# Start-up and tail rescheduling of the trunk kernel: PE warm-up matmuls, first-chunk loads on the ACT queue, a split first gate/up step, and a reworked final norm output

A Trainium2 kernel in raw Bass, reviewed for correctness before it was run.

## The reference

~~~python
import math
import jax, jax.numpy as jnp
from jax import lax
import numpy as np
D_MODEL = 1024
BATCH = 1
SEQ = 256
DEPTH = 4
HEAD_DIM = 128
N_HEADS = D_MODEL // HEAD_DIM
N_DIFF_HEADS = D_MODEL // (2 * HEAD_DIM)
D_FF = 2816
ROPE_THETA = 500000.0
ROT_DIM = HEAD_DIM // 4
Q_BLOCK = 128
N_MIXERS = 3
EPS = 1e-6
NEG = -1e30
SB_NEG = -1e4
N_SB = (DEPTH + 2) // 3
N_DIFF = (DEPTH + 1) // 3
N_FOX = DEPTH // 3
kernel_name = "hybrid_sb_diff_fox_macaron"
F32 = jnp.float32
def rms_norm(x, g):
    xf = x.astype(F32)
    y = xf * lax.rsqrt(jnp.mean(xf * xf, axis=-1, keepdims=True) + EPS)
    return (y * g.astype(F32)).astype(x.dtype)
def swiglu(x, w_gate, w_up, w_down):
    return (jax.nn.silu(x @ w_gate) * (x @ w_up)) @ w_down
def partial_rope(x, pos):
    half = ROT_DIM // 2
    inv = ROPE_THETA ** (-jnp.arange(half, dtype=F32) * 2.0 / ROT_DIM)
    ang = pos.astype(F32)[:, None] * inv[None, :]
    cos = jnp.cos(ang)[None, :, None, :]
    sin = jnp.sin(ang)[None, :, None, :]
    xr = x[..., :ROT_DIM].astype(F32)
    x1, x2 = xr[..., :half], xr[..., half:]
    rot = jnp.concatenate([x1 * cos - x2 * sin, x2 * cos + x1 * sin], axis=-1).astype(x.dtype)
    return jnp.concatenate([rot, x[..., ROT_DIM:]], axis=-1)
def to_heads(t, n_heads):
    B, S, W = t.shape
    return t.reshape(B, S, n_heads, W // n_heads).transpose(0, 2, 1, 3)
def from_heads(t):
    B, H, S, d = t.shape
    return t.transpose(0, 2, 1, 3).reshape(B, S, H * d)
def block_mask(i, n_keys, strict):
    qpos = i * Q_BLOCK + jnp.arange(Q_BLOCK)
    kpos = jnp.arange(n_keys)
    if strict:
        return kpos[None, :] < qpos[:, None]
    return kpos[None, :] <= qpos[:, None]
def rev_excl_cumsum(a, n_kb):
    a4 = a.reshape(*a.shape[:-1], n_kb, Q_BLOCK)
    ar = jnp.arange(Q_BLOCK)
    upper = (ar[None, :] > ar[:, None]).astype(F32)
    within = jnp.einsum('...nc,dc->...nd', a4, upper)
    br = jnp.arange(n_kb)
    upper_b = (br[None, :] > br[:, None]).astype(F32)
    later_blocks = jnp.einsum('...n,mn->...m', jnp.sum(a4, axis=-1), upper_b)
    return (within + later_blocks[..., None]).reshape(a.shape)
def stick_breaking_attention(q, k, v):
    S = q.shape[2]
    scale = HEAD_DIM ** -0.5
    outs = []
    for i in range(S // Q_BLOCK):
        n_keys = (i + 1) * Q_BLOCK
        qb = q[:, :, i * Q_BLOCK:n_keys]
        z = jnp.einsum('bhqd,bhkd->bhqk', qb, k[:, :, :n_keys], preferred_element_type=F32) * scale
        z = jnp.where(block_mask(i, n_keys, strict=True), z, SB_NEG)
        log_one_minus = jax.nn.log_sigmoid(-z)
        w = jnp.exp(z + log_one_minus + rev_excl_cumsum(log_one_minus, i + 1))
        outs.append(jnp.einsum('bhqk,bhkd->bhqd', w.astype(v.dtype), v[:, :, :n_keys]))
    return jnp.concatenate(outs, axis=2)
def differential_attention(q, k, v, lam):
    B, H2, S, _ = q.shape
    Hd = H2 // 2
    scale = HEAD_DIM ** -0.5
    outs = []
    for i in range(S // Q_BLOCK):
        n_keys = (i + 1) * Q_BLOCK
        qb = q[:, :, i * Q_BLOCK:n_keys]
        s = jnp.einsum('bhqd,bhkd->bhqk', qb, k[:, :, :n_keys], preferred_element_type=F32) * scale
        s = jnp.where(block_mask(i, n_keys, strict=False), s, NEG)
        p = jax.nn.softmax(s, axis=-1).reshape(B, Hd, 2, Q_BLOCK, n_keys)
        a = p[:, :, 0] - lam * p[:, :, 1]
        outs.append(jnp.einsum('bhqk,bhkd->bhqd', a.astype(v.dtype), v[:, :, :n_keys]))
    return jnp.concatenate(outs, axis=2)
def forgetting_attention(q, k, v, log_f):
    S = q.shape[2]
    scale = HEAD_DIM ** -0.5
    c = jnp.cumsum(log_f.astype(F32), axis=-1)
    outs = []
    for i in range(S // Q_BLOCK):
        n_keys = (i + 1) * Q_BLOCK
        qb = q[:, :, i * Q_BLOCK:n_keys]
        s = jnp.einsum('bhqd,bhkd->bhqk', qb, k[:, :, :n_keys], preferred_element_type=F32) * scale
        s = s + c[:, :, i * Q_BLOCK:n_keys, None] - c[:, :, None, :n_keys]
        s = jnp.where(block_mask(i, n_keys, strict=False), s, NEG)
        p = jax.nn.softmax(s, axis=-1)
        outs.append(jnp.einsum('bhqk,bhkd->bhqd', p.astype(v.dtype), v[:, :, :n_keys]))
    return jnp.concatenate(outs, axis=2)
def setup_inputs(seed: int = 0) -> dict:
    key = jax.random.key(seed)
    ks = jax.random.split(key, 13)
    D, F = D_MODEL, D_FF
    x = jax.random.normal(ks[0], (BATCH, SEQ, D), F32)
    norm_g = 1.0 + 0.02 * jax.random.normal(ks[1], (DEPTH, 3, D), F32)
    final_g = 1.0 + 0.02 * jax.random.normal(ks[2], (D,), F32)
    ffn_w_gate = jax.random.normal(ks[3], (DEPTH, 2, D, F), F32) * D ** -0.5
    ffn_w_up = jax.random.normal(ks[4], (DEPTH, 2, D, F), F32) * D ** -0.5
    ffn_w_down = jax.random.normal(ks[5], (DEPTH, 2, F, D), F32) * F ** -0.5
    w_qkv = jax.random.normal(ks[6], (DEPTH, D, 3 * D), F32) * D ** -0.5
    w_o = jax.random.normal(ks[7], (DEPTH, D, D), F32) * D ** -0.5
    diff_lambda = 0.1 * jax.random.normal(ks[8], (N_DIFF, 4, HEAD_DIM), F32)
    diff_subln_g = 1.0 + 0.02 * jax.random.normal(ks[9], (N_DIFF, 2 * HEAD_DIM), F32)
    fox_w_f = jax.random.normal(ks[10], (N_FOX, D, N_HEADS), F32) * 0.5 * D ** -0.5
    fox_b_f = 2.0 + 0.1 * jax.random.normal(ks[11], (N_FOX, N_HEADS), F32)
    return {"x": x, "norm_g": norm_g, "final_g": final_g,
            "ffn_w_gate": ffn_w_gate, "ffn_w_up": ffn_w_up, "ffn_w_down": ffn_w_down,
            "w_qkv": w_qkv, "w_o": w_o,
            "diff_lambda": diff_lambda, "diff_subln_g": diff_subln_g,
            "fox_w_f": fox_w_f, "fox_b_f": fox_b_f}
def reference(x, norm_g, final_g, ffn_w_gate, ffn_w_up, ffn_w_down, w_qkv, w_o,
              diff_lambda, diff_subln_g, fox_w_f, fox_b_f):
    S = x.shape[1]
    pos = jnp.arange(S)
    for i in range(DEPTH):
        kind = i % N_MIXERS
        j = i // N_MIXERS
        x = x + 0.5 * swiglu(rms_norm(x, norm_g[i, 0]), ffn_w_gate[i, 0], ffn_w_up[i, 0], ffn_w_down[i, 0])
        h = rms_norm(x, norm_g[i, 1])
        q, k, v = jnp.split(h @ w_qkv[i], 3, axis=-1)
        if kind == 0:
            mix = from_heads(stick_breaking_attention(
                to_heads(q, N_HEADS), to_heads(k, N_HEADS), to_heads(v, N_HEADS)))
        elif kind == 1:
            B_, S_, _ = q.shape
            qh = partial_rope(q.reshape(B_, S_, 2 * N_DIFF_HEADS, HEAD_DIM), pos).transpose(0, 2, 1, 3)
            kh = partial_rope(k.reshape(B_, S_, 2 * N_DIFF_HEADS, HEAD_DIM), pos).transpose(0, 2, 1, 3)
            vh = to_heads(v, N_DIFF_HEADS)
            lam_init = 0.8 - 0.6 * math.exp(-0.3 * i)
            lp = diff_lambda[j].astype(F32)
            lam = jnp.exp(jnp.sum(lp[0] * lp[1])) - jnp.exp(jnp.sum(lp[2] * lp[3])) + lam_init
            o = differential_attention(qh, kh, vh, lam)
            o = rms_norm(o, diff_subln_g[j]) * (1.0 - lam_init)
            mix = from_heads(o)
        else:
            log_f = jax.nn.log_sigmoid((h @ fox_w_f[j] + fox_b_f[j]).astype(F32))
            mix = from_heads(forgetting_attention(
                to_heads(q, N_HEADS), to_heads(k, N_HEADS), to_heads(v, N_HEADS),
                log_f.transpose(0, 2, 1)))
        x = x + mix @ w_o[i]
        x = x + 0.5 * swiglu(rms_norm(x, norm_g[i, 2]), ffn_w_gate[i, 1], ffn_w_up[i, 1], ffn_w_down[i, 1])
    return rms_norm(x, final_g)
_drawn_inputs = setup_inputs
def setup_inputs(seed=0):
    import zlib
    import numpy as np
    out = dict(_drawn_inputs(seed))
    spreads = {}
    factors = {'final_g': 7.805, 'diff_subln_g': 14.876, 'fox_b_f': 31.064, 'fox_w_f': 8.0}
    for name, (base, spread) in spreads.items():
        noise = np.random.default_rng([zlib.crc32(name.encode()), seed]).standard_normal(out[name].shape)
        drawn = base * np.exp(spread * noise) if base else spread * noise
        out[name] = __import__('jax').numpy.asarray(drawn.astype(out[name].dtype))
    for name, factor in factors.items():
        out[name] = (out[name] * factor).astype(out[name].dtype)
    return out
~~~

## The kernel before

This version passed the check below.

Parts that the change does not touch are left out, as marked.

~~~python
import math
from contextlib import ExitStack
import numpy as np
import concourse.bass as bass
from concourse import mybir
F32 = mybir.dt.float32
F32R = mybir.dt.float32r
ALU = mybir.AluOpType
ACT = mybir.ActivationFunctionType
AX_X = mybir.AxisListType.X
P = 128
D, T, FF, DEPTH = 1024, 256, 2816, 4
HD = 128
DT = D // P
TB = T // P
COLS = 256
CHUNK = DT * COLS
HALF = CHUNK // 2
UNITS = FF // COLS
PAIRS = D // COLS
FFN_CHUNKS = 3 * UNITS
ATT_CHUNKS = 4 * PAIRS
CHUNKS = DEPTH * (2 * FFN_CHUNKS + ATT_CHUNKS)
NORMS = 3 * DEPTH + 1
V_BANK = 2, 3, 2, 0
BANKS = 4
HALF_D = D // 2
FIRST_KS = DT // 2
PEELED = 4
RAW = 3
RING = 6
SCALE = HD ** -0.5
EPS = 1e-6
NEG = -1e30
TRI = T + P
ROWS = slice(0, P), slice(P, TRI)
STICK, DIFF, FOX = range(3)
KINDS = [i % 3 for i in range(DEPTH)]
ROT = 32
LAM_INIT = 0.8 - 0.6 * math.exp(-0.3 * KINDS.index(DIFF))
C_ONES, C_IDENT, C_LATER, C_CUM = 0, 128, 256, 384
C_STRICT_T, C_CAUSAL, C_COS, C_SIN, C_ROT = 640, 1024, 1408, 1664, 1920
C_END = 1952
ATT_ORDER = ([("v", 0), ("v", 1), ("q", 0), ("k", 0), ("v", 2), ("v", 3), ("q", 1), ("k", 1)]
             + [x for j in range(2, PAIRS) for x in (("q", j), ("k", j), ("o", j - 2))]
             + [("o", PAIRS - 2), ("o", PAIRS - 1)])
FFN_ORDER = ([("top", 0), ("bottom", 0)]
# ... lines 48 to 81 left out
def trunk(nc, stream, x_in, gains, consts, lam_in, subln_in, wf_in, bf_in, final_in, out):
    with ExitStack() as ctx:
        def sb(name, shape, dt=F32):
            return ctx.enter_context(nc.sbuf_tensor(name, shape, dt))
        def sem(name):
            return ctx.enter_context(nc.semaphore(name))
# ... lines 88 to 98 left out
        k_t = sb("k_t", [P, 2, T])
        w_t = sb("w_t", [P, 2, TRI])
        cst = sb("cst", [P, C_END])
        gain = sb("gain", [P, NORMS, DT])
        r_row = sb("r_row", [P, T])
        r_diag = sb("r_diag", [P, T])
        sums = sb("sums", [P, 2, TB])
        final_gain = sb("final_gain", [P, D])
        mean = sb("mean", [P, TB])
        r_col = sb("r_col", [P, TB])
        half_neg = sb("half_neg", [P, TB])
        warm = sb("warm", [P, 1])
        row_max = sb("row_max", [P, 2, TB])
        neg_max = sb("neg_max", [P, 2, TB])
        row_sum = sb("row_sum", [P, 2, TB])
        row_inv = sb("row_inv", [P, 2, TB])
        lam_q = sb("lam_q", [P, 4])
        lam_p = sb("lam_p", [P, 2])
        lam_e = sb("lam_e", [P, 2])
        lam = sb("lam", [P, 2])
        subln = sb("subln", [P, 2])
        subln_s = sb("subln_s", [P, 2])
        wf = sb("wf", [P, DT, 8])
        bf = sb("bf", [P, 8])
        fg = sb("fg", [P, 4, TB, 8])
        cum_col = sb("cum_col", [P, TB, 8])
        acc = ctx.enter_context(nc.psum_tensor("acc", [P, 4, 512], F32))
        work = ctx.enter_context(nc.psum_tensor("work", [P, 4, 512], F32))
# ... lines 127 to 151 left out
        mixed_psum = sem("mixed_psum")
        logw_ready = sem("logw_ready")
        w_ready = sem("w_ready")
        pv_psum = sem("pv_psum")
        raw_half_loaded, hi_half_ready, lo_half_ready = sem("raw_half_loaded"), sem("hi_half_ready"), sem("lo_half_ready")
        osq_ready, ovar_psum, ovar_ready, or_ready, on_ready = (
            sem("osq_ready"), sem("ovar_psum"), sem("ovar_ready"), sem("or_ready"), sem("on_ready"))
        mix_hi_ready, mix_ready = sem("mix_hi_ready"), sem("mix_ready")
        lam_in_ready, lam_psum, lam_exp, lam_ready = sem("lam_prod"), sem("lam_psum"), sem("lam_exp"), sem("lam_ready")
        f_psum, f_ready, f_ln, logf_ready = sem("f_psum"), sem("f_ready"), sem("f_ln"), sem("logf_ready")
        cum_psum, lf_wide_ready, bias_psum, bias_ready = (
            sem("cum_psum"), sem("lf_wide_ready"), sem("bias_psum"), sem("bias_ready"))
        const_ready = sem("const_ready")
        dve_step, act_step = sem("dve_step"), sem("act_step")
        y_ready, stored = sem("y_ready"), sem("stored")
        ones = cst[:, C_ONES:C_ONES + P]
        ident = cst[:, C_IDENT:C_IDENT + P]
        later = cst[:, C_LATER:C_LATER + P]
        cum = cst[:, C_CUM:C_CUM + 2 * P]
        strict_t = cst[:, C_STRICT_T:C_STRICT_T + TRI]
        causal = cst[:, C_CAUSAL:C_CAUSAL + TRI]
        cos = cst[0:ROT, C_COS:C_COS + T]
        sin = cst[0:ROT, C_SIN:C_SIN + T]
        rot = cst[0:ROT, C_ROT:C_ROT + ROT]
        xg_hi, xg_lo = xg[:, 0], xg[:, 1]
        wide_flat = wide[:].rearrange("p a b -> p (a b)")
        squares = [wide_flat[:, (BANKS + i) * HALF_D:(BANKS + i + 1) * HALF_D] for i in range(2)]
        attn = work[:, 2:4, 0:TRI]
        s_a, s_b, s_c = (scratch[:, i, :].rearrange("p (h c) -> p h c", h=2) for i in range(3))
        head_out = scratch[:, 3, 0:2 * T]
        silu_sb = [scratch[:, 2, tb * COLS:(tb + 1) * COLS] for tb in range(TB)]
        h_sb = [[scratch[:, i, tb * COLS:(tb + 1) * COLS] for tb in range(TB)] for i in range(2)]
        lf_wide = scratch[:].rearrange("p a b -> p (a b)")[:, 0:8 * T].rearrange("p (h b n) -> p h b n", h=8, b=TB)
        both = lambda a: a.unsqueeze(1).broadcast_to([a.shape[0], 2, a.shape[1]])
        flat = lambda a: a.rearrange("p a b -> p (a b)")
        halves = lambda ap: ap.rearrange("p (h t) -> p h t", h=2)
        def proj(w, c):
            return w[:, c % RING, :].rearrange("p (k n) -> p k n", k=DT)
        def down(w, c):
            return w[:, c % RING, :].rearrange("p (k n) -> p k n", k=2)
        def x_part(bank):
            return x[:, bank % TB, bank // TB * HALF_D:(bank // TB + 1) * HALF_D]
        def turned(bank):
            return acc[:, bank, :].rearrange("p (d t) -> p d t", d=FIRST_KS)
        def turned_gained(bank):
            return wide_flat[:, bank * HALF_D:(bank + 1) * HALF_D].rearrange("p (d t) -> p d t", d=FIRST_KS)
        def xg_part(part, bank):
            return part[:, bank // TB * FIRST_KS:(bank // TB + 1) * FIRST_KS, bank % TB * P:(bank % TB + 1) * P]
        def banks_of(n):
            return (0, 2, 1, 3) if n == NORMS - 1 else (0, 1, 2, 3)
        def unit_bank(u, tb):
            return work[:, u % 2 * TB + tb, :]
        def wide_chunk(w, c):
            return w[:, c % RING, :].rearrange("p (k n) -> p k n", k=FIRST_KS)
        def ffn_steps(run, c0):
# ... lines 207 to 212 left out
        def slot_free(eng, c, turn=0):
# ... lines 214 to 218 left out
            if (what, j) in (("down", UNITS - 1), ("o", PAIRS - 1)):
                eng.wait_ge(acc_ready, BANKS * (n + 1))
            elif what == "top":
                eng.wait_ge(top_used, no * UNITS + j + 1 + turn * 2)
            elif what == "bottom":
                eng.wait_ge(gu_psum, (no * UNITS + j) * TB + 2 + turn * 4)
            elif what == "down":
                eng.wait_ge(down_used, no * (UNITS - 1) + j + 1 + turn * 2)
            elif what == "v":
                eng.wait_ge(v_psum, layer * PAIRS + j // 2 * 2 + 2)
            elif what == "o":
                eng.wait_ge(out_used, layer * (PAIRS - 1) + j + 1)
            else:
                eng.wait_ge(qk_psum, 2 * (layer * PAIRS + j) + (what == "k") + 1)
        block = ctx.enter_context(nc.Block())
        @block.sync
        def _(sp):
            def load(c, chunk):
                sp.dma_start(raw[:, c % RAW, :], stream[chunk]).then_inc(raw_loaded[c % RAW], 16)
            sp.dma_start(cst[:, 0:C_LATER], consts[:, 0:C_LATER]).then_inc(ones_loaded, 16)
            sp.dma_start(gain[:], gains).then_inc(gain_loaded, 16)
            for half in range(2):
                cols = slice(half * HALF_D, (half + 1) * HALF_D)
                sp.dma_start(x[:, :, cols], x_in[:, :, cols]).then_inc(x_loaded[half], 16)
                part = slice(half * HALF, (half + 1) * HALF)
                sp.dma_start(raw[:, 0, part], stream[0, :, part]).then_inc(raw_loaded[0] if half else raw_half_loaded, 16)
            for c in range(1, RAW):
                load(c, c)
            for c in range(RAW, PEELED * RAW):
                sp.wait_ge(lo_ready, c - RAW + 1)
                load(c, c)
            for tile, source in ((cst[:, C_LATER:], consts[:, C_LATER:]), (lam_q[:], lam_in), (subln[:], subln_in),
                                 (wf[:], wf_in), (bf[:], bf_in), (final_gain[:], final_in)):
                sp.dma_start(tile, source).then_inc(const_loaded, 16)
            rounds = CHUNKS // RAW - PEELED
            with sp.Fori(0, rounds) as turn:
                for k in range(RAW):
                    sp.wait_ge(lo_ready, turn * RAW + ((PEELED - 1) * RAW + k + 1))
                    load(RAW + k, turn * RAW + (PEELED * RAW + k))
            for c in range((rounds + PEELED) * RAW, CHUNKS):
                sp.wait_ge(lo_ready, c - RAW + 1)
                load(c, c)
            for i, bank in enumerate(banks_of(NORMS - 1)):
                cols = slice(bank // TB * HALF_D, (bank // TB + 1) * HALF_D)
                sp.wait_ge(y_ready, i + 1)
                sp.dma_start(out[:, bank % TB, cols], x_part(bank)).then_inc(stored, 16)
            sp.wait_ge(stored, 16 * BANKS)
        @block.gpsimd
        def _(pool):
            nc.gpsimd.memset(half_neg[:], -0.5).then_inc(const_ready, 1)
            pool.wait_ge(const_ready, 1)
            for n in range(NORMS - 1):
                pool.wait_ge(mean_ready, n + 1)
                nc.gpsimd.tensor_tensor(r_col[:], mean[:], half_neg[:], ALU.pow).then_inc(r_col_ready, 1)
            for tb in range(TB):
                pool.wait_ge(mean_ready, NORMS + tb)
                nc.gpsimd.tensor_tensor(r_col[:, tb:tb + 1], mean[:, tb:tb + 1], half_neg[:, tb:tb + 1],
                                        ALU.pow).then_inc(r_col_ready, 1)
        @block.scalar
        def _(act):
            split = [0]
            own = [0]
            def own_step():
                own[0] += 1
                act.wait_ge(act_step, own[0])
            def hi(c, turn=0):
                act.wait_ge(raw_loaded[c % RAW], 16 * (c // RAW + 1) + turn * (16 * RING // RAW))
                slot_free(act, c, turn)
                nc.scalar.activation(w_hi[:, c % RING, :], raw[:, c % RAW, :], ACT.Copy).then_inc(hi_ready, 1)
            def first_hi(half):
                if half == 0:
                    act.wait_ge(raw_half_loaded, 16)
                    nc.scalar.activation(w_hi[:, 0, 0:HALF], raw[:, 0, 0:HALF], ACT.Copy).then_inc(hi_half_ready, 1)
                else:
                    act.wait_ge(raw_loaded[0], 16)
                    nc.scalar.activation(w_hi[:, 0, HALF:], raw[:, 0, HALF:], ACT.Copy).then_inc(hi_ready, 1)
                    split[0] = 1
            def split_to(c):
# ... lines 297 to 299 left out
            def ffn(layer, n, c0, _, f):
                split_to(c0 + 4)
                def hidden_hi(u, turn):
                    act.wait_ge(h_psum, u + 1 + turn * 2)
                    nc.scalar.activation(m_hi[:, u % 2 * 2:u % 2 * 2 + 2, :], halves(unit_bank(u, 0)),
                                         ACT.Copy).then_inc(h_hi_ready, 1)
                def step(s, c, turn):
# ... lines 307 to 316 left out
                    if s == 0:
                        act.wait_ge(r_col_ready, n + 1)
                    for tb in range(TB):
                        act.wait_ge(gu_psum, u * TB + tb + 1 + turn * 4)
                        nc.scalar.activation(silu_sb[tb], unit_bank(u, tb)[:, 0:COLS], ACT.Silu,
                                             scale=r_col[:, tb:tb + 1]).then_inc(silu_ready, 1)
                    split_next(2)
                for turns, body in ffn_steps(step, c0):
# ... lines 325 to 329 left out
            def attention(layer, n, c0, _, kind):
                first = layer * PAIRS
                kind = KINDS[layer]
                def values(j):
                    split_to(c0 + ATT_ORDER.index(("v", j)) + 3)
                    act.wait_ge(v_psum, first + j + 1)
                    if j == 0:
                        act.wait_ge(r_col_ready, n + 1)
                    half, tb = j // TB, j % TB
                    nc.scalar.activation(v[:, tb, half * HALF_D:(half + 1) * HALF_D], work[:, V_BANK[j], :],
                                         ACT.Identity, scale=r_col[:, tb:tb + 1]).then_inc(v_ready, 1)
                values(0)
                values(1)
                if layer == 0:
                    act.wait_ge(lam_psum, 1)
                    nc.scalar.activation(lam_e[:], work[:, 3, 0:2], ACT.Exp).then_inc(lam_exp, 1)
                if kind == FOX:
                    act.wait_ge(f_ready, 1)
                    nc.scalar.activation(fg[:, 1], fg[:, 0], ACT.Abs).then_inc(act_step, 1)
                    own_step()
                    nc.scalar.activation(fg[:, 1], fg[:, 1], ACT.Exp, scale=-1.0).then_inc(act_step, 1)
                    own_step()
                    nc.scalar.activation(fg[:, 2], fg[:, 1], ACT.Ln, bias=1.0).then_inc(f_ln, 1)
                values(2)
                values(3)
                def weights(b):
                    if kind == STICK:
                        act.wait_ge(logw_ready, KINDS[:layer].count(STICK) * PAIRS + b - first + 1)
                        nc.scalar.activation(w_t[:], s_b, ACT.Exp).then_inc(w_ready, 1)
                    else:
                        maps = 1 if kind == DIFF else 2
                        act.wait_ge(mixed_psum, b + 1)
                        nc.scalar.activation(w_t[:, 0:maps], attn[:, 0:maps], ACT.Copy).then_inc(w_ready, 1)
                def mix(b):
                    act.wait_ge(pv_psum, b + 1)
                    slot = 2 * (b % 2)
                    if kind != DIFF:
# ... lines 367 to 369 left out
                    nc.scalar.activation(head_out, work[:, 0, :], ACT.Copy)
                    nc.scalar.activation(scratch[:, 2, 0:2 * T], work[:, 0, :], ACT.Square).then_inc(osq_ready, 1)
                def sub_norm(b):
                    act.wait_ge(ovar_ready, b - first + 1)
                    nc.scalar.activation(scratch[:, 2, 0:T], scratch[:, 2, 0:T], ACT.Ln).then_inc(act_step, 1)
                    own_step()
                    nc.scalar.activation(scratch[:, 2, 0:T], scratch[:, 2, 0:T], ACT.Exp, scale=-0.5).then_inc(or_ready, 1)
                def sub_norm_split(b):
                    slot = 2 * (b % 2)
                    act.wait_ge(on_ready, b - first + 1)
                    for h in range(2):
                        ins = nc.scalar.activation(m_hi[:, slot + h, :], head_out[:, h * T:(h + 1) * T],
                                                   ACT.Identity, scale=subln_s[:, h:h + 1])
                    ins.then_inc(mix_hi_ready, 1)
                def exponentials(a):
                    act.wait_ge(scores_ready, a + 1)
                    if kind == STICK:
                        nc.scalar.activation(s_b, s_a, ACT.Abs).then_inc(act_step, 1)
                        own_step()
                        nc.scalar.activation(s_b, s_b, ACT.Exp, scale=-1.0).then_inc(act_step, 1)
                        own_step()
                        nc.scalar.activation(s_c, s_b, ACT.Ln, bias=1.0).then_inc(exp_ready, 1)
# ... lines 392 to 416 left out
            def square_sum(n, i):
                bank = banks_of(n)[i]
                if n:
                    act.wait_ge(x_updated, BANKS * (n - 1) + i + 1)
                if n or i >= 2:
                    act.wait_ge(squares_ready, BANKS * n + i - 1)
                nc.scalar.activation(squares[i % 2], x_part(bank), ACT.Square, scale=D ** -0.5,
                                     accum_out=sums[:, bank // TB, bank % TB:bank % TB + 1]).then_inc(squares_ready, 1)
            def gained_hi(n, bank):
                act.wait_ge(turned_ready, BANKS * n + bank + 1)
                nc.scalar.activation(xg_part(xg_hi, bank), turned_gained(bank), ACT.Copy).then_inc(xg_hi_ready, 1)
            def next_input(n):
                if n == 0:
                    for half in range(2):
                        for bank in (2 * half, 2 * half + 1):
                            gained_hi(0, bank)
                        first_hi(half)
                    split_to(1)
                    for bank in range(BANKS):
                        square_sum(0, bank)
                elif n < NORMS - 1:
                    square_sum(n, 0)
                    square_sum(n, 1)
                    gained_hi(n, 0)
                    square_sum(n, 2)
                    gained_hi(n, 1)
                    square_sum(n, 3)
                    gained_hi(n, 2)
                    gained_hi(n, 3)
                else:
                    for i in range(BANKS):
                        square_sum(n, i)
            act.wait_ge(gain_loaded, 16)
            nc.scalar.activation(warm[:], gain[:, 0, 0:1], ACT.Copy)
            next_input(0)
            for phase in phases():
                (attention if phase[3] else ffn)(*phase)
                next_input(phase[1] + 1)
        @block.vector
        def _(dve):
            split = [0]
            own = [0]
            def done(ins):
                own[0] += 1
                ins.then_inc(dve_step, 1)
                dve.wait_ge(dve_step, own[0])
            def lo(c, turn=0):
                dve.wait_ge(hi_ready, c + 1 + turn * RING)
                nc.vector.tensor_tensor(w_lo[:, c % RING, :], raw[:, c % RAW, :], w_hi[:, c % RING, :].bitcast(F32),
                                        ALU.subtract).then_inc(lo_ready, 1)
            def first_lo(half):
                if half == 0:
                    dve.wait_ge(hi_half_ready, 1)
                    nc.vector.tensor_tensor(w_lo[:, 0, 0:HALF], raw[:, 0, 0:HALF], w_hi[:, 0, 0:HALF].bitcast(F32),
                                            ALU.subtract).then_inc(lo_half_ready, 1)
                else:
                    dve.wait_ge(hi_ready, 1)
                    nc.vector.tensor_tensor(w_lo[:, 0, HALF:], raw[:, 0, HALF:], w_hi[:, 0, HALF:].bitcast(F32),
                                            ALU.subtract).then_inc(lo_ready, 1)
                    split[0] = 1
            def split_to(c):
# ... lines 478 to 480 left out
            def norm_mean(n):
                dve.wait_ge(squares_ready, BANKS * (n + 1))
                nc.vector.scalar_tensor_tensor(out=mean[:], in0=sums[:, 0, :], scalar=EPS, in1=sums[:, 1, :],
                                               op0=ALU.add, op1=ALU.add).then_inc(mean_ready, 1)
            def norm_diag(n):
                dve.wait_ge(r_col_ready, n + 1)
                for tb in range(TB):
                    ins = nc.vector.tensor_scalar(r_diag[:, tb * P:(tb + 1) * P], ident, r_col[:, tb:tb + 1], None,
# ... lines 489 to 493 left out
            def ffn(layer, n, c0, _, f):
# ... lines 495 to 502 left out
                def step(s, c, turn):
# ... lines 504 to 513 left out
                    if s == 0:
                        dve.wait_ge(r_col_ready, n + 1)
                    for tb in range(TB):
                        dve.wait_ge(silu_ready, u * TB + tb + 1 + turn * 4)
                        nc.vector.scalar_tensor_tensor(out=h_sb[u % 2][tb], in0=unit_bank(u, tb)[:, COLS:2 * COLS],
                                                       scalar=r_col[:, tb:tb + 1], in1=silu_sb[tb], op0=ALU.mult,
                                                       op1=ALU.mult).then_inc(h_ready, 1)
                    split_next(2)
                for turns, body in ffn_steps(step, c0):
# ... lines 523 to 527 left out
            def attention(layer, n, c0, _, kind):
# ... lines 529 to 538 left out
                if layer == 0:
                    lp = lam_q[:].rearrange("p (a b) -> p a b", b=2)
                    nc.vector.tensor_tensor(lam_p[:], lp[:, :, 0], lp[:, :, 1], ALU.mult).then_inc(lam_in_ready, 1)
                if kind == DIFF:
                    nc.vector.tensor_scalar(subln_s[:], subln[:], 1.0 - LAM_INIT, None, ALU.mult)
# ... lines 544 to 566 left out
                def forget_bias():
# ... lines 568 to 575 left out
                    dve.wait_ge(bias_ready, PAIRS)
                def scale_qk(dst, bank, count, scale):
                    dve.wait_ge(qk_psum, count)
                    nc.vector.scalar_tensor_tensor(out=dst[:], in0=halves(work[:, bank, :]), scalar=scale,
                                                   in1=both(r_row[:]), op0=ALU.mult,
                                                   op1=ALU.mult).then_inc(rope_in if kind == DIFF else qk_ready, 1)
                def rotate(dst, bank, k):
                    turned = wide[0:ROT, 0:2, 0:T]
# ... lines 584 to 600 left out
                def sub_norm(b):
                    dve.wait_ge(or_ready, b - first + 1)
                    nc.vector.tensor_tensor(halves(head_out), halves(head_out), both(scratch[:, 2, 0:T]),
                                            ALU.mult).then_inc(on_ready, 1)
                def sub_norm_split(b):
                    slot = 2 * (b % 2)
# ... lines 607 to 613 left out
                def mask(a):
# ... lines 615 to 630 left out
                    done(ins)
                    nc.vector.tensor_scalar(neg_max[:], row_max[:], -1.0, None, ALU.mult).then_inc(scores_ready, 1)
                def normalise(a):
                    dve.wait_ge(exp_ready, a + 1)
# ... lines 635 to 705 left out
                split_to(c0 + ATT_CHUNKS + 1)
            def update(n, i, scale):
                bank = banks_of(n)[i]
                dve.wait_ge(acc_ready, BANKS * (n - 1) + i + 1)
                nc.vector.scalar_tensor_tensor(out=x_part(bank), in0=acc[:, bank, :], scalar=scale, in1=x_part(bank),
                                               op0=ALU.mult, op1=ALU.add).then_inc(x_updated, 1)
            def gained(n, bank):
                by_row = gain[:, n, bank // TB * FIRST_KS:(bank // TB + 1) * FIRST_KS]
                dve.wait_ge(turned_psum, BANKS * n + bank + 1)
                nc.vector.tensor_tensor(turned_gained(bank), turned(bank),
                                        by_row.unsqueeze(2).broadcast_to([P, FIRST_KS, P]),
                                        ALU.mult).then_inc(turned_ready, 1)
            def gained_lo(n, bank):
                dve.wait_ge(xg_hi_ready, BANKS * n + bank + 1)
                nc.vector.tensor_tensor(xg_part(xg_lo, bank), turned_gained(bank), xg_part(xg_hi, bank).bitcast(F32),
                                        ALU.subtract).then_inc(xg_ready, 1)
            def next_input(n, scale):
                if n == 0:
                    for half in range(2):
                        gained(0, 2 * half)
                        gained(0, 2 * half + 1)
                        gained_lo(0, 2 * half)
                        gained_lo(0, 2 * half + 1)
                        first_lo(half)
                    split_to(1)
                elif n < NORMS - 1:
                    update(n, 0, scale)
                    update(n, 1, scale)
                    gained(n, 0)
                    update(n, 2, scale)
                    gained(n, 1)
                    gained_lo(n, 0)
                    update(n, 3, scale)
                    gained_lo(n, 1)
                    gained(n, 2)
                    gained_lo(n, 2)
                    gained(n, 3)
                    gained_lo(n, 3)
                else:
                    update(n, 0, scale)
                    update(n, 1, scale)
                    final_mean(0)
                    update(n, 2, scale)
                    final_output(0)
                    update(n, 3, scale)
                    final_mean(1)
                    final_output(1)
            def final_mean(tb):
                dve.wait_ge(squares_ready, BANKS * (NORMS - 1) + 2 * tb + 2)
                nc.vector.scalar_tensor_tensor(out=mean[:, tb:tb + 1], in0=sums[:, 0, tb:tb + 1], scalar=EPS,
                                               in1=sums[:, 1, tb:tb + 1], op0=ALU.add,
                                               op1=ALU.add).then_inc(mean_ready, 1)
            def final_output(tb):
                dve.wait_ge(r_col_ready, NORMS + tb)
                for half in range(2):
                    part = x_part(TB * half + tb)
                    nc.vector.scalar_tensor_tensor(out=part, in0=part, scalar=r_col[:, tb:tb + 1],
                                                   in1=final_gain[:, half * HALF_D:(half + 1) * HALF_D],
                                                   op0=ALU.mult, op1=ALU.mult).then_inc(y_ready, 1)
            dve.wait_ge(gain_loaded, 16)
            next_input(0, 1.0)
            for phase in phases():
                (attention if phase[3] else ffn)(*phase)
                next_input(phase[1] + 1, 1.0 if phase[3] else 0.5)
        @block.tensor
        def _(pe):
            def product(dst, a_hi, a_lo, b_hi, b_lo, start, stop, skip=False):
                nc.tensor.matmul(dst, a_hi, b_hi, start=start, stop=False, skip_group_check=skip)
                nc.tensor.matmul(dst, a_hi, b_lo, start=False, stop=False, skip_group_check=skip)
                return nc.tensor.matmul(dst, a_lo, b_hi, start=False, stop=stop, skip_group_check=skip)
            def project(dst, c, col, row_of=None):
# ... lines 777 to 794 left out
            def contract_last(c, slot, n):
                for i, bank in enumerate(banks_of(n)):
                    contract_bank(c, slot, bank, False, True).then_inc(acc_ready, 1)
                    if 0 < i < BANKS - 1 and n < NORMS - 1:
                        turn_part(n, i - 1)
            def turn_part(n, bank):
                if n:
                    pe.wait_ge(x_updated, BANKS * (n - 1) + bank + 1)
                elif bank % TB == 0:
                    pe.wait_ge(x_loaded[bank // TB], 16)
# ... lines 805 to 807 left out
            def norm_row(n):
                pe.wait_ge(r_diag_ready, n // 3 + 1)
                nc.tensor.matmul(acc[:, 1, 0:T], ones, r_diag[:], start=True, stop=True).then_inc(r_row_psum, 1)
            def ffn(layer, n, c0, _, f):
                def gate_up(u, tb, c, ks):
                    tokens = slice(tb * P, (tb + 1) * P)
                    for k in ks:
                        ins = product(unit_bank(u, tb), xg_hi[:, k, tokens], xg_lo[:, k, tokens],
                                      wide_chunk(w_hi, c)[:, k % FIRST_KS, :], wide_chunk(w_lo, c)[:, k % FIRST_KS, :],
                                      start=k == 0, stop=k == DT - 1)
                    return ins
                top, bottom = range(FIRST_KS), range(FIRST_KS, DT)
                def very_first_step(u):
                    pe.wait_ge(ones_loaded, 16)
                    turn_part(0, 0)
                    turn_part(0, 1)
                    pe.wait_ge(lo_half_ready, 1)
                    for tb in range(TB):
                        pe.wait_ge(xg_ready, tb + 1)
                        gate_up(u, tb, c0, (0, 1))
                    turn_part(0, 2)
                    turn_part(0, 3)
                    pe.wait_ge(lo_ready, 1)
                    gate_up(u, 0, c0, (2, 3))
                    gate_up(u, 1, c0, (2, 3)).then_inc(top_used, 1)
                def first_step(u):
                    turn_part(n, 2)
                    pe.wait_ge(lo_ready, c0 + 1)
                    pe.wait_ge(xg_ready, BANKS * n + 1)
                    gate_up(u, 0, c0, top)
                    turn_part(n, 3)
                    pe.wait_ge(xg_ready, BANKS * n + 2)
                    gate_up(u, 1, c0, top).then_inc(top_used, 1)
                def step(s, c, turn):
                    u = f * UNITS + s
                    if s == 0:
                        first_step(u) if n else very_first_step(u)
                    else:
                        pe.wait_ge(lo_ready, c + 1 + turn * RING)
                        gate_up(u, 0, c, top)
                        gate_up(u, 1, c, top).then_inc(top_used, 1)
                        hidden(u - 1, turn)
                    pe.wait_ge(lo_ready, c + 2 + turn * RING)
                    for tb in range(TB):
                        if s == 0:
                            pe.wait_ge(xg_ready, BANKS * n + 3 + tb)
                        gate_up(u, tb, c + 1, bottom).then_inc(gu_psum, 1)
                    if s == UNITS - 1:
                        unit_down(s - 1, c + 2, turn, (0, 1))
# ... lines 857 to 867 left out
                def unit_down(s, c, turn, banks=(0, 1, 2, 3)):
                    u = f * UNITS + s
                    if banks[0] == 0:
                        pe.wait_ge(lo_ready, c + 1 + turn * RING)
                        pe.wait_ge(h_split, u + 1 + turn * 2)
                    return contract_pair(c, u % 2 * 2, s == 0, banks)
                def last_down():
                    u, c = f * UNITS + UNITS - 1, c0 + FFN_CHUNKS - 1
                    pe.wait_ge(lo_ready, c + 1)
                    pe.wait_ge(h_split, u + 1)
                    contract_last(c, u % 2 * 2, n + 1)
# ... lines 879 to 882 left out
            def attention(layer, n, c0, _, kind):
# ... lines 884 to 887 left out
                def values(js):
                    half = js[0] // 2
                    for part in range(2):
                        c = c0 + ATT_ORDER.index(("v", 2 * half + part))
                        pe.wait_ge(lo_ready, c + 1)
                        for j in js:
                            tokens = slice(j % TB * P, (j % TB + 1) * P)
                            if half == 0:
                                pe.wait_ge(xg_ready, BANKS * n + TB * part + j + 1)
                            for k in range(part * FIRST_KS, (part + 1) * FIRST_KS):
                                ins = product(work[:, V_BANK[j], :], xg_hi[:, k, tokens], xg_lo[:, k, tokens],
# ... lines 899 to 904 left out
                def lambda_sums():
                    pe.wait_ge(lam_in_ready, 1)
                    nc.tensor.matmul(work[:, 3, 0:2], ones, lam_p[:], start=True, stop=True).then_inc(lam_psum, 1)
                def forget_logits():
                    for tb in range(TB):
# ... lines 910 to 915 left out
                def head_projection(c, bank, h):
                    pe.wait_ge(lo_ready, c + 1)
                    ins = project(work[:, bank, h * T:(h + 1) * T], c, h * P)
                    if h:
                        ins.then_inc(qk_psum, 1)
                def rotate(t, bank, j, k):
                    pe.wait_ge(rope_in, 2 * j + k)
                    nc.tensor.matmul(work[0:ROT, bank, :], rot, flat(t[0:ROT]), start=True,
                                     stop=True).then_inc(rope_psum, 1)
                def forget_cums():
                    pe.wait_ge(logf_ready, 1)
                    nc.tensor.matmul(work[:, 3, 0:8], cum[:, 0:P], fg[:, 3, 0, :], start=True, stop=True)
                    nc.tensor.matmul(work[:, 3, 8:16], ones, fg[:, 3, 0, :], start=True, stop=False)
                    nc.tensor.matmul(work[:, 3, 8:16], cum[:, 0:P], fg[:, 3, 1, :], start=False,
                                     stop=True).then_inc(cum_psum, 1)
                def forget_bias(pairs):
                    pe.wait_ge(lf_wide_ready, 1)
# ... lines 933 to 1066 left out
def kernel(x, norm_g, final_g, ffn_w_gate, ffn_w_up, ffn_w_down, w_qkv, w_o,
# ... lines 1068 to 1107 left out
    args = [nc.dram_tensor(f"{name}_dram", arr.shape, F32, kind="ExternalInput").ap() for name, arr in arrays.items()]
    out = nc.dram_tensor("out_dram", (P, TB, D), F32, kind="ExternalOutput").ap()
# ... lines 1110 to 1113 left out
~~~

## The change

The change shortens both ends of the kernel. At the start, dummy matmuls keep TensorE busy, the first weight chunk and the gains are loaded from the ACT queue beside x, and the first gate/up unit runs its hi·hi products as soon as the hi parts exist, with the correction products following. At the end, the last quarter of x is multiplied by the final gain on VectorE while its mean square is still being computed. ScalarE then applies the row scale, and that quarter is stored from a separate buffer.

~~~diff
--- before.py
+++ after.py
@@ -26,8 +26,9 @@
 BANKS = 4
 HALF_D = D // 2
 FIRST_KS = DT // 2
 PEELED = 4
+IDLE_TURNS = 11
 RAW = 3
 RING = 6
 SCALE = HD ** -0.5
 EPS = 1e-6
@@ -107,8 +108,9 @@
         mean = sb("mean", [P, TB])
         r_col = sb("r_col", [P, TB])
         half_neg = sb("half_neg", [P, TB])
         warm = sb("warm", [P, 1])
+        idle_in = sb("idle_in", [P, P])
         row_max = sb("row_max", [P, 2, TB])
         neg_max = sb("neg_max", [P, 2, TB])
         row_sum = sb("row_sum", [P, 2, TB])
         row_inv = sb("row_inv", [P, 2, TB])
@@ -160,11 +162,12 @@
         lam_in_ready, lam_psum, lam_exp, lam_ready = sem("lam_prod"), sem("lam_psum"), sem("lam_exp"), sem("lam_ready")
         f_psum, f_ready, f_ln, logf_ready = sem("f_psum"), sem("f_ready"), sem("f_ln"), sem("logf_ready")
         cum_psum, lf_wide_ready, bias_psum, bias_ready = (
             sem("cum_psum"), sem("lf_wide_ready"), sem("bias_psum"), sem("bias_ready"))
-        const_ready = sem("const_ready")
+        const_ready, idle_ready = sem("const_ready"), sem("idle_ready")
         dve_step, act_step = sem("dve_step"), sem("act_step")
         y_ready, stored = sem("y_ready"), sem("stored")
+        last_gained_ready, last_ready = sem("last_gained_ready"), sem("last_ready")
         ones = cst[:, C_ONES:C_ONES + P]
         ident = cst[:, C_IDENT:C_IDENT + P]
         later = cst[:, C_LATER:C_LATER + P]
         cum = cst[:, C_CUM:C_CUM + 2 * P]
@@ -176,8 +179,9 @@
         xg_hi, xg_lo = xg[:, 0], xg[:, 1]
         wide_flat = wide[:].rearrange("p a b -> p (a b)")
         squares = [wide_flat[:, (BANKS + i) * HALF_D:(BANKS + i + 1) * HALF_D] for i in range(2)]
         attn = work[:, 2:4, 0:TRI]
+        last_gained = wide_flat[:, 0:HALF_D]
         s_a, s_b, s_c = (scratch[:, i, :].rearrange("p (h c) -> p h c", h=2) for i in range(3))
         head_out = scratch[:, 3, 0:2 * T]
         silu_sb = [scratch[:, 2, tb * COLS:(tb + 1) * COLS] for tb in range(TB)]
         h_sb = [[scratch[:, i, tb * COLS:(tb + 1) * COLS] for tb in range(TB)] for i in range(2)]
@@ -235,14 +239,11 @@
         def _(sp):
             def load(c, chunk):
                 sp.dma_start(raw[:, c % RAW, :], stream[chunk]).then_inc(raw_loaded[c % RAW], 16)
             sp.dma_start(cst[:, 0:C_LATER], consts[:, 0:C_LATER]).then_inc(ones_loaded, 16)
-            sp.dma_start(gain[:], gains).then_inc(gain_loaded, 16)
             for half in range(2):
                 cols = slice(half * HALF_D, (half + 1) * HALF_D)
                 sp.dma_start(x[:, :, cols], x_in[:, :, cols]).then_inc(x_loaded[half], 16)
-                part = slice(half * HALF, (half + 1) * HALF)
-                sp.dma_start(raw[:, 0, part], stream[0, :, part]).then_inc(raw_loaded[0] if half else raw_half_loaded, 16)
             for c in range(1, RAW):
                 load(c, c)
             for c in range(RAW, PEELED * RAW):
                 sp.wait_ge(lo_ready, c - RAW + 1)
@@ -259,13 +260,18 @@
                 sp.wait_ge(lo_ready, c - RAW + 1)
                 load(c, c)
             for i, bank in enumerate(banks_of(NORMS - 1)):
                 cols = slice(bank // TB * HALF_D, (bank // TB + 1) * HALF_D)
-                sp.wait_ge(y_ready, i + 1)
-                sp.dma_start(out[:, bank % TB, cols], x_part(bank)).then_inc(stored, 16)
+                if i == BANKS - 1:
+                    sp.wait_ge(last_ready, 1)
+                    sp.dma_start(out[:, bank % TB, cols], last_gained).then_inc(stored, 16)
+                else:
+                    sp.wait_ge(y_ready, i + 1)
+                    sp.dma_start(out[:, bank % TB, cols], x_part(bank)).then_inc(stored, 16)
             sp.wait_ge(stored, 16 * BANKS)
         @block.gpsimd
         def _(pool):
+            nc.gpsimd.memset(idle_in[:], 1.0).then_inc(idle_ready, 1)
             nc.gpsimd.memset(half_neg[:], -0.5).then_inc(const_ready, 1)
             pool.wait_ge(const_ready, 1)
             for n in range(NORMS - 1):
                 pool.wait_ge(mean_ready, n + 1)
@@ -426,13 +432,15 @@
                 act.wait_ge(turned_ready, BANKS * n + bank + 1)
                 nc.scalar.activation(xg_part(xg_hi, bank), turned_gained(bank), ACT.Copy).then_inc(xg_hi_ready, 1)
             def next_input(n):
                 if n == 0:
-                    for half in range(2):
-                        for bank in (2 * half, 2 * half + 1):
-                            gained_hi(0, bank)
-                        first_hi(half)
+                    first_hi(0)
+                    gained_hi(0, 0)
+                    gained_hi(0, 1)
+                    first_hi(1)
                     split_to(1)
+                    gained_hi(0, 2)
+                    gained_hi(0, 3)
                     for bank in range(BANKS):
                         square_sum(0, bank)
                 elif n < NORMS - 1:
                     square_sum(n, 0)
@@ -445,8 +453,17 @@
                     gained_hi(n, 3)
                 else:
                     for i in range(BANKS):
                         square_sum(n, i)
+                    act.wait_ge(last_gained_ready, 1)
+                    act.wait_ge(r_col_ready, NORMS + 1)
+                    nc.scalar.activation(last_gained, last_gained, ACT.Identity,
+                                         scale=r_col[:, 1:2]).then_inc(last_ready, 1)
+            for half in range(2):
+                part = slice(half * HALF, (half + 1) * HALF)
+                act.dma_start(raw[:, 0, part], stream[0, :, part]).then_inc(raw_loaded[0] if half else raw_half_loaded, 16)
+                if half == 0:
+                    act.dma_start(gain[:], gains).then_inc(gain_loaded, 16)
             act.wait_ge(gain_loaded, 16)
             nc.scalar.activation(warm[:], gain[:, 0, 0:1], ACT.Copy)
             next_input(0)
             for phase in phases():
@@ -723,11 +740,14 @@
                 if n == 0:
                     for half in range(2):
                         gained(0, 2 * half)
                         gained(0, 2 * half + 1)
+                        if half == 0:
+                            first_lo(0)
                         gained_lo(0, 2 * half)
                         gained_lo(0, 2 * half + 1)
-                        first_lo(half)
+                        if half == 0:
+                            first_lo(1)
                     split_to(1)
                 elif n < NORMS - 1:
                     update(n, 0, scale)
                     update(n, 1, scale)
@@ -745,24 +765,27 @@
                     update(n, 0, scale)
                     update(n, 1, scale)
                     final_mean(0)
                     update(n, 2, scale)
-                    final_output(0)
+                    final_output(0, 0)
                     update(n, 3, scale)
+                    final_output(0, 1)
+                    final_gained()
                     final_mean(1)
-                    final_output(1)
+                    final_output(1, 0)
             def final_mean(tb):
                 dve.wait_ge(squares_ready, BANKS * (NORMS - 1) + 2 * tb + 2)
                 nc.vector.scalar_tensor_tensor(out=mean[:, tb:tb + 1], in0=sums[:, 0, tb:tb + 1], scalar=EPS,
                                                in1=sums[:, 1, tb:tb + 1], op0=ALU.add,
                                                op1=ALU.add).then_inc(mean_ready, 1)
-            def final_output(tb):
+            def final_output(tb, half):
                 dve.wait_ge(r_col_ready, NORMS + tb)
-                for half in range(2):
-                    part = x_part(TB * half + tb)
-                    nc.vector.scalar_tensor_tensor(out=part, in0=part, scalar=r_col[:, tb:tb + 1],
-                                                   in1=final_gain[:, half * HALF_D:(half + 1) * HALF_D],
-                                                   op0=ALU.mult, op1=ALU.mult).then_inc(y_ready, 1)
+                part = x_part(TB * half + tb)
+                nc.vector.scalar_tensor_tensor(out=part, in0=part, scalar=r_col[:, tb:tb + 1],
+                                               in1=final_gain[:, half * HALF_D:(half + 1) * HALF_D],
+                                               op0=ALU.mult, op1=ALU.mult).then_inc(y_ready, 1)
+            def final_gained():
+                nc.vector.tensor_tensor(last_gained, x_part(3), final_gain[:, HALF_D:], ALU.mult).then_inc(last_gained_ready, 1)
             dve.wait_ge(gain_loaded, 16)
             next_input(0, 1.0)
             for phase in phases():
                 (attention if phase[3] else ffn)(*phase)
@@ -816,21 +839,51 @@
                                       wide_chunk(w_hi, c)[:, k % FIRST_KS, :], wide_chunk(w_lo, c)[:, k % FIRST_KS, :],
                                       start=k == 0, stop=k == DT - 1)
                     return ins
                 top, bottom = range(FIRST_KS), range(FIRST_KS, DT)
+                def gate_up_hi(u, tb, c, ks):
+                    for k in ks:
+                        nc.tensor.matmul(unit_bank(u, tb), xg_hi[:, k, tb * P:(tb + 1) * P],
+                                         wide_chunk(w_hi, c)[:, k % FIRST_KS, :], start=k == 0, stop=False)
+                def gate_up_rest(u, tb, c, ks):
+                    tokens = slice(tb * P, (tb + 1) * P)
+                    for k in ks:
+                        nc.tensor.matmul(unit_bank(u, tb), xg_hi[:, k, tokens], wide_chunk(w_lo, c)[:, k % FIRST_KS, :],
+                                         start=False, stop=False)
+                        ins = nc.tensor.matmul(unit_bank(u, tb), xg_lo[:, k, tokens],
+                                               wide_chunk(w_hi, c)[:, k % FIRST_KS, :], start=False, stop=k == DT - 1)
+                    return ins
                 def very_first_step(u):
+                    pe.wait_ge(idle_ready, 1)
+                    for _ in range(IDLE_TURNS):
+                        nc.tensor.matmul(work[:, 3, 0:P], idle_in[:], idle_in[:], start=True, stop=True)
                     pe.wait_ge(ones_loaded, 16)
                     turn_part(0, 0)
                     turn_part(0, 1)
+                    turn_part(0, 2)
+                    turn_part(0, 3)
+                    pe.wait_ge(hi_half_ready, 1)
+                    for tb in range(TB):
+                        pe.wait_ge(xg_hi_ready, tb + 1)
+                        gate_up_hi(u, tb, c0, (0, 1))
                     pe.wait_ge(lo_half_ready, 1)
                     for tb in range(TB):
                         pe.wait_ge(xg_ready, tb + 1)
-                        gate_up(u, tb, c0, (0, 1))
-                    turn_part(0, 2)
-                    turn_part(0, 3)
+                        gate_up_rest(u, tb, c0, (0, 1))
+                    pe.wait_ge(hi_ready, 1)
+                    for tb in range(TB):
+                        gate_up_hi(u, tb, c0, (2, 3))
                     pe.wait_ge(lo_ready, 1)
-                    gate_up(u, 0, c0, (2, 3))
-                    gate_up(u, 1, c0, (2, 3)).then_inc(top_used, 1)
+                    gate_up_rest(u, 0, c0, (2, 3))
+                    gate_up_rest(u, 1, c0, (2, 3)).then_inc(top_used, 1)
+                    pe.wait_ge(hi_ready, 2)
+                    for tb in range(TB):
+                        pe.wait_ge(xg_hi_ready, 3 + tb)
+                        gate_up_hi(u, tb, c0 + 1, bottom)
+                    pe.wait_ge(lo_ready, 2)
+                    for tb in range(TB):
+                        pe.wait_ge(xg_ready, 3 + tb)
+                        gate_up_rest(u, tb, c0 + 1, bottom).then_inc(gu_psum, 1)
                 def first_step(u):
                     turn_part(n, 2)
                     pe.wait_ge(lo_ready, c0 + 1)
                     pe.wait_ge(xg_ready, BANKS * n + 1)
@@ -839,10 +892,13 @@
                     pe.wait_ge(xg_ready, BANKS * n + 2)
                     gate_up(u, 1, c0, top).then_inc(top_used, 1)
                 def step(s, c, turn):
                     u = f * UNITS + s
+                    if s == 0 and n == 0:
+                        very_first_step(u)
+                        return
                     if s == 0:
-                        first_step(u) if n else very_first_step(u)
+                        first_step(u)
                     else:
                         pe.wait_ge(lo_ready, c + 1 + turn * RING)
                         gate_up(u, 0, c, top)
                         gate_up(u, 1, c, top).then_inc(top_used, 1)
~~~

## The check

The check is the build for the chip, then a run in the instruction-level simulator with its race detector on. The run must end, and the outputs must be finite and agree with the reference within bounds. The ways it can end:

A. it passes
B. a data race: two accesses to the same memory (SBUF, PSUM or DRAM) that nothing orders, a PSUM bank conflict among them
C. a semaphore race: a wait that different increments can meet, or an increment or clear that is not ordered with a wait and can change what the wait sees
D. deadlock or hang: instructions wait on each other for ever, whether the build finds the cycle, the simulator stops, or the run times out
E. NaN or inf turns up in an output or on the way
F. wrong values: finite, but they differ from the reference by more than the check allows
G. a read of memory that was never written or still holds another tile's data, or an access out of bounds
H. the build refuses the kernel: no space, an operand or instruction that the hardware rules do not allow, or a check of the builder such as low-precision accumulation
I. the chip stops the program with an error

## The review, before the run

**Final norm, VectorE order (least trusted).** For n = 12 the DVE stream is now `update(n, 3, scale)`, `final_output(0, 1)`, `final_gained()`, `final_mean(1)`, `final_output(1, 0)`.
- `update(n, 3)` writes `x_part(3)`, since `banks_of(12)` is (0, 2, 1, 3). `final_gained` reads `x_part(3)` two DVE instructions later and has no wait of its own.
- The only wait between them is `dve.wait_ge(r_col_ready, NORMS + tb)` with tb = 0, so value 13. That increment follows `mean_ready` 13, which `final_mean(0)` raises before `update(n, 2)` is issued. It was already met in `final_output(0, 0)` and says nothing about `update(n, 3)`.
- The old tail was ordered. `final_mean(1)` waited for `squares_ready` 52, which ACT raises only after `x_updated`, so every later read of `x_part(1)` or `x_part(3)` followed a semaphore. `final_gained` now stands before that wait.

The Trainium skill's page "VectorE: DVE Perf Modes" says the drain between DVE instructions does not make a same-engine read-after-write safe. It also reports that one intervening DVE op removed the stale read on the chip, so silicon may return right values here.

A checker that orders by semaphores would still see an unordered write and read. The kernel treats same-engine hazards this way everywhere visible: `done(ins)` before `neg_max`, `own_step()` between ACT passes, and pool waiting on its own `const_ready`. Even the write-after-write on `squares[i % 2]`, which has another ACT op in between, is guarded by `act.wait_ge(squares_ready, BANKS * n + i - 1)`. `final_gained` has no such guard.

**`last_gained` buffer.** It aliases `turned_gained(0)`. ACT's last read, `gained_hi(11, 0)`, is ordered by the `xg_hi_ready` wait in `gained_lo(11, 0)`. `squares` starts at column 2048, so there is no overlap. ACT's in-place scale waits for `last_gained_ready` 1 and `r_col_ready` 14; pool makes 12 + 2 increments. Safe.

**Stores.** `y_ready` 1, 2, 3 match banks 0, 2, 1 in DVE order. Bank 3 uses `last_ready`. `stored` reaches 64. Safe.

**Start-up deadlock.**
- ACT runs first_hi(0), gained_hi 0 and 1, first_hi(1), split_to(1), gained_hi 2 and 3.
- DVE runs gained 0 and 1, first_lo(0), gained_lo 0 and 1, first_lo(1), gained 2 and 3, gained_lo 2 and 3.
- PE finishes all four `turn_part` calls before it needs any hi part.
- Every wait points to an earlier item in another stream, so there is no cycle.

**First gate/up.** Each of k = 0..7 gets hi·hi, hi·lo and lo·hi in its own bank. Start is only at k = 0, and stop is on the last correction at k = 7. `top_used` rises by 1 and `gu_psum` by 2, as before. `hi_half_ready`, `lo_half_ready`, `hi_ready` 1 and 2, and `lo_ready` 1 and 2 cover the weight slices read. The early return skips the bottom gate/up work of s == 0, which `very_first_step` now does itself, and otherwise should skip only work that belongs to s > 0, though some of the lines after it are not shown.

**Raw slot 0.** ACT's DMA and SP's `load(3)` both raise `raw_loaded[0]`. The second waits for `lo_ready` 1, which follows ACT's wait for 16. Safe.

**x for `square_sum(0, ·)`.** It still follows gained_hi 3, hence PE's `x_loaded` waits.

**Warm-up.** Eleven fp32 matmuls write `work[:, 3, 0:P]` from a memset tile behind `idle_ready`. No one reads the result, and unit 1 restarts the bank with start=True. Safe.

**Space.** `idle_in` costs 512 bytes per partition. Estimated use is about 206 KiB of roughly 208 KiB usable, so it is tight but fits.

**Numerics.** (x·g)·r replaces (x·r)·g in one quarter, which is only a rounding difference.

Chances: A 21%, B 68%, C 3%, D 2%, E 1%, F 2%, G 1%, H 2%, I 0%.

Forecast: B.

## The result

The version failed with a data race.

~~~text
RaceCondition: Single-core race (core 0)
READ(x) without proper synchronization with prior op WRITE(x) which is DVE instruction #995, but this READ is only synchronized with DVE instructions through #992.
Prior Instruction I-3370 : DVE TensorScalarPtr wait:S[acc_ready]>=48 out=[dt.float32@x_set+1536:[[2048, 128], [1, 512]]] in=[dt.float32@acc_set+1536:[[2048, 128], [1, 512]], 0.5, dt.float32@x_set+1536:[[2048, 128], [1, 512]]] op0=AluOpType.mult reverse0=False op1=AluOpType.add reverse1=False apply_transpose=False is_tensor_scalar_addr=False is_scalar_tensor_tensor=True is_tensor_tensor_scan=False negate_second_output=False  update:S[x_updated]++1
Current Instruction I-3373 : DVE TensorTensor out=[dt.float32@wide_set:[[3072, 128], [1, 512]]] in=[dt.float32@x_set+1536:[[2048, 128], [1, 512]], dt.float32@final_gain_set+512:[[1024, 128], [1, 512]]] op=AluOpType.mult  update:S[last_gained_ready]++1
~~~

## The repair

A later version passed the same check. Against the failing version:

~~~diff
--- before.py
+++ after.py
@@ -778,18 +778,19 @@
                                                in1=sums[:, 1, tb:tb + 1], op0=ALU.add,
                                                op1=ALU.add).then_inc(mean_ready, 1)
             def final_output(tb, half):
                 dve.wait_ge(r_col_ready, NORMS + tb)
                 part = x_part(TB * half + tb)
                 nc.vector.scalar_tensor_tensor(out=part, in0=part, scalar=r_col[:, tb:tb + 1],
                                                in1=final_gain[:, half * HALF_D:(half + 1) * HALF_D],
                                                op0=ALU.mult, op1=ALU.mult).then_inc(y_ready, 1)
             def final_gained():
+                dve.wait_ge(x_updated, BANKS * (NORMS - 1))
                 nc.vector.tensor_tensor(last_gained, x_part(3), final_gain[:, HALF_D:], ALU.mult).then_inc(last_gained_ready, 1)
             dve.wait_ge(gain_loaded, 16)
             next_input(0, 1.0)
             for phase in phases():
                 (attention if phase[3] else ffn)(*phase)
                 next_input(phase[1] + 1, 1.0 if phase[3] else 0.5)
         @block.tensor
         def _(pe):
             def product(dst, a_hi, a_lo, b_hi, b_lo, start, stop, skip=False):
~~~

## Why

**The fault.** On the last norm, n = 12, VectorE issues these steps in this order:

~~~python
                    final_mean(0)
                    update(n, 2, scale)
                    final_output(0, 0)
                    update(n, 3, scale)
                    final_output(0, 1)
                    final_gained()
~~~

`banks_of(12)` is (0, 2, 1, 3), so `update(n, 3, scale)` handles bank 3. It writes `x_part(3)`, which is `x[:, 1, 512:1024]`, element offset 1024 + 512 = 1536.

`final_gained` reads the same bytes through `nc.vector.tensor_tensor(last_gained, x_part(3), final_gain[:, HALF_D:], ALU.mult)` and contains no wait.

**How the message arises.** Both operands in the message carry `x_set+1536`. The prior instruction waits for `S[acc_ready]>=48`, which is BANKS * 11 + 3 + 1, so it is this `update`. The current one updates `last_gained_ready`, so it is `final_gained`.

The checker asks what completion `final_gained` can rely on. The nearest wait is the one in `final_output(0, 1)`: `r_col_ready` at NORMS + 0 = 13. GpSimd raises that after `mean_ready` 13, which `final_mean(0)` raises.

The wait therefore reaches back only as far as `final_mean(0)`. Counting engine instructions back from #995 gives `final_output(0, 0)` as #994, `update(n, 2)` as #993 and `final_mean(0)` as #992. That agrees with "only synchronized with DVE instructions through #992".

`update(n, 3)` waits for `acc_ready`, which concerns TensorE. Its own completion raises `x_updated`, and nothing on VectorE waited for that before the read.

In the version before, the read of `x_part(3)` came after `final_mean(1)`. That step waits for `squares_ready` 12 * 4 + 4 = 52. ScalarE raises 52 only after its own wait for `x_updated` 48. Moving the gain product ahead of the mean took the read out of that chain.

**The repair.** One line is added:

~~~python
                dve.wait_ge(x_updated, BANKS * (NORMS - 1))
~~~

The threshold is 4 * 12 = 48. `update` runs four times for each n from 1 to 12, so the 48th increment is raised by the completion of `update(12, 3)`. Since `x_updated` only rises and its last increment belongs to the write in question, no earlier increment can meet the wait.

The wait cannot block for ever. VectorE issued that update earlier in its own stream, and the one wait that `update` itself holds is on `acc_ready`, which the change leaves as it was.

This is a cure. It makes the read start after the write has completed, and it does not depend on an intervening instruction being long enough.

The repaired version differs by this line alone and passed. The warm-up matmuls, the loads moved to ScalarE's queue, the split first step, the reuse of `wide` as `last_gained` and the new stores are all still in it. None of them caused the failure.

**Not settled.** The run stopped at the race, so it does not show whether the failing version's output values would have been right. Nor is it shown what the extra wait costs in time. Waiting for `squares_ready` 52 instead would also order the read but would hold it until ScalarE had finished its sums; not run.

## On a chip

The skill page "VectorE: DVE Perf Modes" reports stale same-engine reads between consecutive VectorE ops on trn2, and also that one intervening op removed them. Here `final_output(0, 1)` stands between the write and the read, so harm is unlikely on that evidence, but no semaphore guarantees the order. Nothing shown ran this kernel on a chip.

## The review in hindsight

The review named the fault exactly: the pair `update(n, 3)` and `final_gained`, both on `x_part(3)`, with no wait between that covers the write. The deciding step was giving the only nearby wait its value. `r_col_ready` 13 had been met through `final_mean(0)`, so it "says nothing about `update(n, 3)`". The #992 in the message agrees with that. The review also saw that the intervening op might spare the chip while the checker still objected, and it read the kernel's habit of guarding same-engine hazards as a sign of what the check demands.

One small flaw is the space line. "Estimated use is about 206 KiB" is given without its sum. The conclusion held, since the repaired version still has `idle_in` and passed. The `last_gained` paragraph also traces only the norm's use of `wide`, while `rotate` uses it too with `turned = wide[0:ROT, 0:2, 0:T]`. The pass of the repaired version closes that point as well.

## What to carry to other kernels

When an instruction is moved earlier on the same engine, list the waits it used to stand behind and check which writes those waits covered, including writes by that engine itself. Give each remaining wait its number and follow it back to the instruction whose completion raises it. A wait that was already met earlier orders nothing issued since. Program order on VectorE is not enough for a read after a write: if the producer already raises a semaphore, check that the read waits for a count that cannot be reached before that producer has completed.
